# A change to a kernel

A Trainium2 kernel in Tile. Each change is traced through the code before it is run; then its result is given, and at the end why.

## The inputs

From the reference program:

~~~python
D_MODEL = 1024
BATCH = 1
SEQ = 1024
DEPTH = 1
DEC_BATCH = 8
DEC_SEQ = 8
PAST_LEN = 8192
PAGE_SIZE = 128
N_META = 16
D_CONV = D_MODEL
D_POOL = D_MODEL
CONV_WIDTH = 31
POOL_WINDOWS = (2, 4, 8, 16)
N_POOL_GROUPS = len(POOL_WINDOWS)
POOL_GROUP = D_POOL // N_POOL_GROUPS
POOL_MAX = max(POOL_WINDOWS)
CONV_BUF = CONV_WIDTH - 1
POOL_BUF = POOL_MAX - 1
RMS_EPS = 1e-6
LN_EPS = 1e-5
SPLITS = (D_CONV, D_CONV, D_CONV, D_POOL, D_POOL, D_MODEL, D_MODEL)
D_IN = sum(SPLITS)
kernel_name = "gated_conformer_conv_multiscale_pool_decoder_step"
_drawn_inputs = setup_inputs
def setup_inputs(seed: int = 0) -> dict:
    key = jax.random.key(seed)
    ks = jax.random.split(key, 20)
    f32 = jnp.float32
    nrm = lambda k, s, sc: jax.random.normal(k, s, f32) * sc
    return {
        'x_prompt': nrm(ks[0], (BATCH, SEQ, D_MODEL), 1.0),
        'x_sample': nrm(ks[1], (DEC_BATCH, DEC_SEQ, D_MODEL), 1.0),
        'state_conv': nrm(ks[2], (DEPTH, DEC_BATCH, CONV_BUF, D_CONV), 0.5),
        'state_pool': nrm(ks[3], (DEPTH, DEC_BATCH, POOL_BUF, D_POOL), 1.0),
        'meta_tokens': nrm(ks[4], (N_META, D_MODEL), 1.0),
        'norm_g': 1.0 + nrm(ks[5], (DEPTH, D_MODEL), 0.1),
        'w_in': nrm(ks[6], (DEPTH, D_MODEL, D_IN), D_MODEL ** -0.5),
        'conv_w': nrm(ks[7], (DEPTH, CONV_WIDTH, D_CONV), CONV_WIDTH ** -0.5),
        'conv_b': nrm(ks[8], (DEPTH, D_CONV), 0.01),
        'ln_g': 1.0 + nrm(ks[9], (DEPTH, D_CONV), 0.1),
        'ln_b': nrm(ks[10], (DEPTH, D_CONV), 0.01),
        'w_conv_out': nrm(ks[11], (DEPTH, D_CONV, D_MODEL), D_CONV ** -0.5),
        'w_pool_mix': nrm(ks[12], (DEPTH, N_POOL_GROUPS, POOL_GROUP, POOL_GROUP), POOL_GROUP ** -0.5),
        'pool_scale': 1.0 + nrm(ks[13], (DEPTH, D_POOL), 0.1),
        'w_pool_out': nrm(ks[14], (DEPTH, D_POOL, D_MODEL), D_POOL ** -0.5),
        'w_out': nrm(ks[15], (DEPTH, D_MODEL, D_MODEL), D_MODEL ** -0.5),
        'final_g': 1.0 + nrm(ks[16], (D_MODEL,), 0.1),
    }
def setup_inputs(seed=0):
    import zlib
    import numpy as np
    out = dict(_drawn_inputs(seed))
    spreads = {}
    factors = {'conv_b': 8.0, 'ln_b': 30.904}
    for name, (base, spread) in spreads.items():
        noise = np.random.default_rng([zlib.crc32(name.encode()), seed]).standard_normal(out[name].shape)
        drawn = base * np.exp(spread * noise) if base else spread * noise
        out[name] = __import__('jax').numpy.asarray(drawn.astype(out[name].dtype))
    for name, factor in factors.items():
        out[name] = (out[name] * factor).astype(out[name].dtype)
    return out
~~~

## The kernel

This version passes the check below.

~~~python
from contextlib import ExitStack
import concourse.bass as bass
import concourse.tile as tile
from concourse import mybir
from concourse._compat import with_exitstack
F32 = mybir.dt.float32
F32R = mybir.dt.float32r
AF = mybir.ActivationFunctionType
ALU = mybir.AluOpType
P = 128
D = 1024
NK = D // P
META = 16
SEQ = 1024
TP = META + SEQ
DB, DS = 8, 8
TS = DB * DS
TALL = TP + TS
N1 = TALL // 3
SKIP = 12
T2 = TALL - SKIP
N2 = T2 // 3
TP2 = TP - SKIP
CW = 31
CB = CW - 1
PB = 15
EW = CB + TP + DB * (CB + DS)
PW = TP + DB * (PB + DS)
WINDOWS = (2, 4, 8, 16)
RMS_EPS = 1e-6
LN_EPS = 1e-5
NSLOT = 38
CONV_LATER = 4000
VG, GG, SG, PG, PSG, GAG, GBG = (8 * i for i in range(7))
OFF_NG, OFF_CB, OFF_LG, OFF_LB, OFF_PS, OFF_CW = 0, 8, 16, 24, 32, 40
NPAR = 40 + NK * CW
@with_exitstack
def hybrid_trunk_kernel(
    ctx: ExitStack,
    tc: tile.TileContext,
    xT: bass.AP,
    xres: bass.AP,
    sconv: bass.AP,
    spool: bass.AP,
    par: bass.AP,
    fg: bass.AP,
    w_in: bass.AP,
    w_co: bass.AP,
    w_mix: bass.AP,
    w_po: bass.AP,
    w_out: bass.AP,
    y_prompt: bass.AP,
    y_sample: bass.AP,
    o_cp: bass.AP,
    o_pp: bass.AP,
    o_cs: bass.AP,
    o_ps: bass.AP,
):
    nc = tc.nc
    act, dve, pe, pool, sp = nc.scalar, nc.vector, nc.tensor, nc.gpsimd, nc.sync
    const = ctx.enter_context(tc.tile_pool(name="const", bufs=1))
    wp = ctx.enter_context(tc.tile_pool(name="wp", bufs=3))
    sl = ctx.enter_context(tc.tile_pool(name="sl", bufs=NSLOT))
    sm = ctx.enter_context(tc.tile_pool(name="sm", bufs=2))
    dram = ctx.enter_context(tc.tile_pool(name="dram", bufs=1, space=bass.MemoryType.DRAM))
    ps3 = ctx.enter_context(tc.tile_pool(name="ps3", bufs=2, space=bass.MemoryType.PSUM))
    ps1 = ctx.enter_context(tc.tile_pool(name="ps1", bufs=2, space=bass.MemoryType.PSUM))
    def slot(name, n=T2, dt=F32):
        return sl.tile([P, n], dt, tag="slot", name=name, bufs=NSLOT, padded_shape=[P, TALL])
    def bank3(name):
        return ps3.tile([P, 3, 512], F32, tag="bank3", name=name)
    pv = const.tile([P, NPAR], F32, name="pv")
    ones = const.tile([P, P], F32, name="ones")
    eps_r = const.tile([P, 1], F32, name="eps_r")
    eps_l = const.tile([P, 1], F32, name="eps_l")
    dve.memset(ones, 1.0 / D)
    dve.memset(eps_r, RMS_EPS)
    dve.memset(eps_l, LN_EPS)
    def col(off, i):
        return pv[:, off + i : off + i + 1]
    def split(dst_h, dst_l, src):
        act.copy(dst_h, src)
        dve.tensor_tensor(dst_l, src, dst_h.bitcast(F32), ALU.subtract)
    def load_w(src, name):
        raw = wp.tile([P, NK, P], F32, tag="raw", name=f"raw_{name}", bufs=2)
        sp.dma_start(out=raw, in_=src)
        h = wp.tile([P, NK, P], F32R, tag="wh", name=f"wh_{name}")
        l = wp.tile([P, NK, P], F32R, tag="wl", name=f"wl_{name}")
        split(h, l, raw)
        return h, l
    def gemm(out, w, xs, c0, n, ns=range(3), nk=NK, m0=0):
        wh, wl = w
        xh, xl = xs
        for k in range(nk):
            for i, (a, b) in enumerate(((wh, xh), (wh, xl), (wl, xh))):
                for j in ns:
                    pe.matmul(
                        out[:, j, :n],
                        a[:, k, m0 : m0 + P],
                        b[k][:, c0 + j * n : c0 + (j + 1) * n],
                        start=(k == 0 and i == 0),
                        stop=(k == nk - 1 and i == 2),
                    )
    def v3(ap, n):
        return ap.rearrange("p (a b) -> p a b", b=n)
    def refine(r, a, t):
        dve.tensor_tensor(t, r, r, ALU.mult)
        dve.scalar_tensor_tensor(t, t, -0.5, a, ALU.mult, ALU.mult)
        dve.scalar_tensor_tensor(r, t, 1.5, r, ALU.add, ALU.mult)
    sp.dma_start(out=pv, in_=par)
    w_first = [load_w(w_in[PG + j], f"p{j}") for j in range(2)]
    xs = [slot(f"x{k}", TALL) for k in range(NK)]
    hh = [slot(f"hh{k}", TALL, F32R) for k in range(NK)]
    hl = [slot(f"hl{k}", TALL, F32R) for k in range(NK)]
    for j in range(3):
        c = slice(j * N1, (j + 1) * N1)
        for k in range(NK):
            sp.dma_start(out=xs[k][:, c], in_=xT[k, :, c])
    out_first = [bank3(f"pp{j}") for j in range(2)]
    for j in range(3):
        c = slice(j * N1, (j + 1) * N1)
        ss = ps1.tile([P, 512], F32, tag="ps1", name=f"ss{j}")
        for k in range(NK):
            sq = slot(f"sq{j}_{k}", N1)
            act.activation(sq, xs[k][:, c], AF.Square)
            pe.matmul(ss[:, :N1], ones, sq, start=(k == 0), stop=(k == NK - 1))
        a = slot(f"ms{j}", N1)
        r = slot(f"rs{j}", N1)
        t = slot(f"rt{j}", N1)
        dve.tensor_scalar(a, ss[:, :N1], RMS_EPS, None, ALU.add)
        act.activation(r, a, AF.Sqrt)
        dve.reciprocal(r, r)
        refine(r, a, t)
        for k in range(NK):
            dve.scalar_tensor_tensor(xs[k][:, c], xs[k][:, c], col(OFF_NG, k), r, ALU.mult, ALU.mult)
            split(hh[k][:, c], hl[k][:, c], xs[k][:, c])
        for i in range(2):
            gemm(out_first[i], w_first[i], (hh, hl), 0, N1, ns=(j,))
    hx = (hh, hl)
    q = ([], [])
    st = ctx.enter_context(ExitStack())
    stp = st.enter_context(tc.tile_pool(name="stp", bufs=2))
    def pool_in(j, ps, pooled):
        e = stp.tile([P, PW], F32, tag="pe", name=f"pe{j}")
        es = e[:, TP:].rearrange("p (b t) -> p b t", t=PB + DS)
        stg = stp.tile([P, DB, PB], F32, tag="pst", name=f"pst{j}")
        sp.dma_start(out=stg, in_=spool[j])
        pool.tensor_copy(es[:, :, :PB], stg)
        act.copy(v3(e[:, : 2 * N1], N1), ps[:, :2, :N1])
        act.copy(e[:, 2 * N1 : TP], ps[:, 2, : TP - 2 * N1])
        act.copy(es[:, :, PB:], v3(ps[:, 2, TP - 2 * N1 : N1], DS))
        sp.dma_start(out=o_pp[j], in_=e[:, TP - PB : TP])
        sp.dma_start(out=o_ps[j], in_=es[:, :, DS:])
        w = WINDOWS[j // 2]
        s, d = e, 1
        while d < w:
            s2 = stp.tile([P, PW], F32, tag="pwin", name=f"pw{j}_{d}")
            lo = 2 * d - 1
            dve.tensor_tensor(s2[:, lo:], s[:, lo:], s[:, lo - d : PW - d], ALU.add)
            s, d = s2, 2 * d
        dst = slot(f"pool{j}")
        ss_ = s[:, TP:].rearrange("p (b t) -> p b t", t=PB + DS)
        if w > SKIP + 1:
            lo = w - 1
            dve.memset(dst[:, : lo - SKIP], 0.0)
        else:
            lo = SKIP
        dve.scalar_tensor_tensor(dst[:, lo - SKIP : TP2], s[:, lo:TP], 1.0 / w, e[:, lo:TP], ALU.mult, ALU.subtract)
        dve.scalar_tensor_tensor(v3(dst[:, TP2:], DS), ss_[:, :, PB:], 1.0 / w, es[:, :, PB:], ALU.mult, ALU.subtract)
        h, l = slot(f"poolh{j}", dt=F32R), slot(f"pooll{j}", dt=F32R)
        split(h, l, dst)
        pooled[0].append(h)
        pooled[1].append(l)
    for g in range(4):
        pooled = ([], [])
        for j in (2 * g, 2 * g + 1):
            if g == 0:
                ps = out_first[j]
            else:
                w = load_w(w_in[PG + j], f"p{j}")
                ps = bank3(f"pp{j}")
                gemm(ps, w, hx, 0, N1)
            pool_in(j, ps, pooled)
        mraw = wp.tile([P, 2, 2 * P], F32, tag="raw", name=f"mraw{g}", bufs=2)
        sp.dma_start(out=mraw, in_=w_mix[g])
        wm = [wp.tile([P, 2, 2 * P], F32R, tag=f"m{x}", name=f"m{x}{g}", bufs=1) for x in "hl"]
        split(wm[0], wm[1], mraw)
        for i in range(2):
            j = 2 * g + i
            w = load_w(w_in[PSG + j], f"ps{j}")
            ps = bank3(f"pps{j}")
            gemm(ps, w, hx, SKIP, N2)
            gate = slot(f"gate{j}")
            act.activation(v3(gate, N2), ps[:, :, :N2], AF.Silu)
            ps = bank3(f"pmix{j}")
            gemm(ps, wm, pooled, 0, N2, nk=2, m0=i * P)
            dve.scalar_tensor_tensor(
                v3(gate, N2), ps[:, :, :N2], col(OFF_PS, j), v3(gate, N2), ALU.mult, ALU.mult
            )
            h, l = slot(f"qh{j}", dt=F32R), slot(f"ql{j}", dt=F32R)
            split(h, l, gate)
            q[0].append(h)
            q[1].append(l)
    d_brb = dram.tile([NK, P, T2], F32, name="d_brb")
    d_sga = dram.tile([NK, P, T2], F32, name="d_sga")
    d_sgb = dram.tile([NK, P, T2], F32, name="d_sgb")
    for d in range(NK):
        w = load_w(w_po[d], f"po{d}")
        ps = bank3(f"ppo{d}")
        gemm(ps, w, q, 0, N2)
        o = slot(f"brb{d}")
        act.copy(v3(o, N2), ps[:, :, :N2])
        act.dma_start(out=d_brb[d], in_=o)
    st.close()
    stc = ctx.enter_context(tc.tile_pool(name="stc", bufs=2))
    conv = []
    csum = slot("csum")
    def conv_chunk(i, e):
        es = e[:, CB + TP :].rearrange("p (b t) -> p b t", t=CB + DS)
        c = slot(f"c{i}")
        cp, cs = c[:, :TP2], v3(c[:, TP2:], DS)
        for k in range(CW):
            wk = col(OFF_CW, i * CW + k)
            sp_, ss_ = e[:, SKIP + k : TP + k], es[:, :, k : k + DS]
            if k == 0:
                act.activation(cp, sp_, AF.Identity, bias=col(OFF_CB, i), scale=wk)
                act.activation(cs, ss_, AF.Identity, bias=col(OFF_CB, i), scale=wk)
            else:
                dve.scalar_tensor_tensor(cp, sp_, wk, cp, ALU.mult, ALU.add)
                dve.scalar_tensor_tensor(cs, ss_, wk, cs, ALU.mult, ALU.add)
        conv.append(c)
        if i == 1:
            dve.tensor_tensor(csum, conv[0], conv[1], ALU.add)
        elif i > 1:
            dve.tensor_tensor(csum, csum, c, ALU.add)
    for i in range(NK):
        w = load_w(w_in[GG + i], f"g{i}")
        ps = bank3(f"pg{i}")
        gemm(ps, w, hx, 0, N1)
        sg = slot(f"sg{i}", TALL)
        act.activation(v3(sg, N1), ps[:, :, :N1], AF.Sigmoid)
        w = load_w(w_in[VG + i], f"v{i}")
        ps = bank3(f"pv{i}")
        gemm(ps, w, hx, 0, N1)
        e = stc.tile([P, EW], F32, tag="ce", name=f"ce{i}")
        es = e[:, CB + TP :].rearrange("p (b t) -> p b t", t=CB + DS)
        stg = stc.tile([P, DB, CB], F32, tag="cst", name=f"cst{i}")
        sp.dma_start(out=stg, in_=sconv[i])
        pool.memset(e[:, :CB], 0.0)
        pool.tensor_copy(es[:, :, :CB], stg)
        dve.tensor_tensor(v3(e[:, CB : CB + 2 * N1], N1), ps[:, :2, :N1], v3(sg[:, : 2 * N1], N1), ALU.mult)
        dve.tensor_tensor(e[:, CB + 2 * N1 : CB + TP], ps[:, 2, : TP - 2 * N1], sg[:, 2 * N1 : TP], ALU.mult)
        dve.tensor_tensor(es[:, :, CB:], v3(ps[:, 2, TP - 2 * N1 : N1], DS), v3(sg[:, TP:], DS), ALU.mult)
        sp.dma_start(out=o_cp[i], in_=e[:, TP : TP + CB])
        sp.dma_start(out=o_cs[i], in_=es[:, :, DS:])
        keep = tc.cur_priority
        tc.cur_priority = keep + CONV_LATER
        conv_chunk(i, e)
        tc.cur_priority = keep
    def gate_block(d, base, dst, name):
        w = load_w(w_in[base + d], f"{name}{d}")
        ps = bank3(f"p{name}{d}")
        gemm(ps, w, hx, SKIP, N2)
        o = slot(f"{name}o{d}")
        act.activation(v3(o, N2), ps[:, :, :N2], AF.Sigmoid)
        act.dma_start(out=dst[d], in_=o)
    for d in range(NK):
        gate_block(d, GAG, d_sga, "ga")
    for d in range(6):
        gate_block(d, GBG, d_sgb, "gb")
    ps = bank3("pmean")
    for j in range(3):
        pe.matmul(ps[:, j, :N2], ones, csum[:, j * N2 : (j + 1) * N2], start=True, stop=True)
    mean = slot("mean")
    act.copy(v3(mean, N2), ps[:, :, :N2])
    vsum = slot("vsum")
    for i in range(NK):
        dve.tensor_tensor(conv[i], conv[i], mean, ALU.subtract)
        if i == 0:
            act.activation(vsum, conv[i], AF.Square)
        else:
            sq = slot(f"csq{i}")
            act.activation(sq, conv[i], AF.Square)
            dve.tensor_tensor(vsum, vsum, sq, ALU.add)
    for d in range(6, NK):
        gate_block(d, GBG, d_sgb, "gb")
    ps = bank3("pvar")
    for j in range(3):
        pe.matmul(ps[:, j, :N2], ones, vsum[:, j * N2 : (j + 1) * N2], start=True, stop=True)
    var, rstd, tmp = slot("var"), slot("rstd"), slot("tmp")
    dve.tensor_scalar(v3(var, N2), ps[:, :, :N2], LN_EPS, None, ALU.add)
    act.activation(rstd, var, AF.Sqrt)
    dve.reciprocal(rstd, rstd)
    refine(rstd, var, tmp)
    for i in range(NK):
        dve.tensor_tensor(conv[i], conv[i], rstd, ALU.mult)
        act.activation(conv[i], conv[i], AF.Silu, bias=col(OFF_LB, i), scale=col(OFF_LG, i))
    cx = ([], [])
    for i in range(NK):
        w = load_w(w_in[SG + i], f"s{i}")
        ps = bank3(f"psl{i}")
        gemm(ps, w, hx, SKIP, N2)
        sa = slot(f"sa{i}")
        act.activation(v3(sa, N2), ps[:, :, :N2], AF.Silu)
        dve.tensor_tensor(sa, sa, conv[i], ALU.mult)
        h, l = slot(f"cxh{i}", dt=F32R), slot(f"cxl{i}", dt=F32R)
        split(h, l, sa)
        cx[0].append(h)
        cx[1].append(l)
    mx = ([], [])
    for d in range(NK):
        w = load_w(w_co[d], f"co{d}")
        t = slot(f"t{d}")
        sga, sgb = slot(f"lga{d}"), slot(f"lgb{d}")
        sp.dma_start(out=t, in_=d_brb[d])
        sp.dma_start(out=sgb, in_=d_sgb[d])
        sp.dma_start(out=sga, in_=d_sga[d])
        dve.tensor_tensor(t, t, sgb, ALU.mult)
        ps = bank3(f"pco{d}")
        gemm(ps, w, cx, 0, N2)
        dve.tensor_tensor(v3(sga, N2), ps[:, :, :N2], v3(sga, N2), ALU.mult)
        dve.tensor_tensor(sga, sga, t, ALU.add)
        h, l = slot(f"mxh{d}", dt=F32R), slot(f"mxl{d}", dt=F32R)
        split(h, l, sga)
        mx[0].append(h)
        mx[1].append(l)
    wo = ([], [])
    for k in range(NK):
        raw = wp.tile([P, D], F32, tag="raw", name=f"raw_wo{k}", bufs=2)
        sp.dma_start(out=raw, in_=w_out[k])
        if k < 3:
            h = wp.tile([P, D], F32R, tag="wh", name=f"wh_wo{k}")
            l = wp.tile([P, D], F32R, tag="wl", name=f"wl_wo{k}")
        else:
            h, l = slot(f"woh{k}", D, F32R), slot(f"wol{k}", D, F32R)
        split(h, l, raw)
        wo[0].append(h)
        wo[1].append(l)
    fgb = slot("fgb", D)
    sp.dma_start(out=fgb, in_=fg.to_broadcast([P, D]))
    for i in range(9):
        lo = META - SKIP + i * P
        r0 = 0
        if i == 8:
            lo, r0 = T2 - P, P - TS
        xr = slot(f"xr{i}", D)
        sp.dma_start(out=xr[r0:], in_=xres[i * P : i * P + P - r0])
        ps = bank3(f"pwo{i}")
        for k in range(NK):
            for s, (a, b) in enumerate(((mx[0], wo[0]), (mx[0], wo[1]), (mx[1], wo[0]))):
                for n in range(2):
                    pe.matmul(
                        ps[:, n, :],
                        a[k][:, lo : lo + P],
                        b[k][:, n * 512 : (n + 1) * 512],
                        start=(k == 0 and s == 0),
                        stop=(k == NK - 1 and s == 2),
                    )
        dve.tensor_tensor(v3(xr[r0:], 512), ps[r0:, :2, :], v3(xr[r0:], 512), ALU.add)
        junk = slot(f"junk{i}", D)
        s4 = sm.tile([P, 4], F32, tag="s4", name=f"s4_{i}")
        a, r, t, u = (s4[r0:, x : x + 1] for x in range(4))
        act.activation(junk[r0:], xr[r0:], AF.Square, accum_out=a)
        dve.tensor_scalar(a, a, 1.0 / D, RMS_EPS, ALU.mult, ALU.add)
        act.activation(r, a, AF.Sqrt)
        dve.reciprocal(r, r)
        refine(r, a, t)
        dve.scalar_tensor_tensor(xr[r0:], xr[r0:], r, fgb[r0:], ALU.mult, ALU.mult)
        dst = y_sample if i == 8 else y_prompt[i * P : (i + 1) * P]
        sp.dma_start(out=dst, in_=xr[r0:])
_INS = ["xT", "xres", "sconv", "spool", "par", "fg", "w_in", "w_co", "w_mix", "w_po", "w_out"]
_OUTS = [(SEQ, D), (TS, D), (NK, P, CB), (NK, P, PB), (NK, P, DB, CB), (NK, P, DB, PB)]
def kernel(**inputs):
    import numpy as np
    import concourse.bacc as bacc
    from concourse.bass_utils import run_bass_kernel_spmd
    g = {k: np.asarray(v) for k, v in inputs.items()}
    def blocks(w):
        return np.ascontiguousarray(w.reshape(NK, P, -1, P).transpose(2, 1, 0, 3))
    def cols(v):
        return v.reshape(NK, P).T
    toks = np.concatenate([g["x_prompt"][0], g["x_sample"].reshape(TS, D)], axis=0)
    x_all = np.concatenate([g["meta_tokens"], toks], axis=0)
    data = {
        "xT": np.ascontiguousarray(x_all.T).reshape(NK, P, TALL),
        "xres": np.ascontiguousarray(toks),
        "sconv": np.ascontiguousarray(g["state_conv"][0].reshape(DB, CB, NK, P).transpose(2, 3, 0, 1)),
        "spool": np.ascontiguousarray(g["state_pool"][0].reshape(DB, PB, NK, P).transpose(2, 3, 0, 1)),
        "par": np.ascontiguousarray(
            np.concatenate(
                [
                    cols(g["norm_g"][0]),
                    cols(g["conv_b"][0]),
                    cols(g["ln_g"][0]),
                    cols(g["ln_b"][0]),
                    cols(g["pool_scale"][0]),
                    g["conv_w"][0].reshape(CW, NK, P).transpose(2, 1, 0).reshape(P, NK * CW),
                ],
                axis=1,
            )
        ),
        "fg": np.ascontiguousarray(g["final_g"].reshape(1, D)),
        "w_in": blocks(g["w_in"][0]),
        "w_co": blocks(g["w_conv_out"][0]),
        "w_mix": np.ascontiguousarray(g["w_pool_mix"][0].reshape(4, 2, P, 2 * P).transpose(0, 2, 1, 3)),
        "w_po": blocks(g["w_pool_out"][0]),
        "w_out": np.ascontiguousarray(g["w_out"][0]).reshape(NK, P, D),
    }
    nc = bacc.Bacc("TRN2", target_bir_lowering=False, num_devices=1, dynamic_dma_scratch_size=1024)
    arrays, args = {}, []
    for name in _INS:
        a = data[name]
        arrays[f"in_{name}"] = a
        args.append(nc.dram_tensor(f"in_{name}", a.shape, mybir.dt.from_np(a.dtype), kind="ExternalInput").ap())
    for i, shape in enumerate(_OUTS):
        args.append(nc.dram_tensor(f"out_{i}", shape, F32, kind="ExternalOutput").ap())
    with tile.TileContext(nc) as tc:
        hybrid_trunk_kernel(tc, *args)
    r = run_bass_kernel_spmd(nc, [arrays], core_ids=[0]).results[0]
    o = [np.asarray(r[f"out_{i}"]) for i in range(len(_OUTS))]
    return (
        o[0].reshape(1, SEQ, D),
        o[1].reshape(DB, DS, D),
        np.ascontiguousarray(o[2].transpose(2, 0, 1)).reshape(1, 1, CB, D),
        np.ascontiguousarray(o[3].transpose(2, 0, 1)).reshape(1, 1, PB, D),
        np.ascontiguousarray(o[4].transpose(2, 3, 0, 1)).reshape(1, DB, CB, D),
        np.ascontiguousarray(o[5].transpose(2, 3, 0, 1)).reshape(1, DB, PB, D),
    )
~~~

## The check

Each version is built for the chip and then run in the instruction-level simulator with its race detector on. The run must end, and the outputs must be finite and agree with the reference within bounds. A version can fail by a data race, a semaphore race, a deadlock, NaN or inf, wrong values, a read of memory that it has not written, or a refusal by the build. The simulator fills memory that was never written with NaN and refuses most reads of bytes that still belong to an earlier tile. Tile gives a tile its slot at its first write; tiles of one tag take their slots in the order in which the code first writes them, while other ready work may be reordered; a deadlock over slots is found when the kernel is built.

## Change 1, to the kernel above

~~~diff
--- before.py
+++ after.py
@@ -1,4 +1,4 @@
-from contextlib import ExitStack
+from contextlib import ExitStack, contextmanager
 import concourse.bass as bass
 import concourse.tile as tile
 from concourse import mybir
@@ -31,6 +31,8 @@
 LN_EPS = 1e-5
 NSLOT = 38
 CONV_LATER = 4000
+NX = 4
+ORDER = "c0 b0 b1 c1 b2 b3 c2 b4 b5 b6 b7 c3 a0 a1 c4 a2 a3 c5 a4 a5 c6 a6 a7 c7 s0 s1 s2 s3"
 VG, GG, SG, PG, PSG, GAG, GBG = (8 * i for i in range(7))
 OFF_NG, OFF_CB, OFF_LG, OFF_LB, OFF_PS, OFF_CW = 0, 8, 16, 24, 32, 40
 NPAR = 40 + NK * CW
@@ -44,6 +46,7 @@
     spool: bass.AP,
     par: bass.AP,
     fg: bass.AP,
+    idn: bass.AP,
     w_in: bass.AP,
     w_co: bass.AP,
     w_mix: bass.AP,
@@ -70,24 +73,34 @@
     def bank3(name):
         return ps3.tile([P, 3, 512], F32, tag="bank3", name=name)
     pv = const.tile([P, NPAR], F32, name="pv")
+    ident = const.tile([P, P], F32, name="ident")
     ones = const.tile([P, P], F32, name="ones")
-    eps_r = const.tile([P, 1], F32, name="eps_r")
-    eps_l = const.tile([P, 1], F32, name="eps_l")
-    dve.memset(ones, 1.0 / D)
-    dve.memset(eps_r, RMS_EPS)
-    dve.memset(eps_l, LN_EPS)
+    pool.memset(ones, 1.0 / D)
     def col(off, i):
         return pv[:, off + i : off + i + 1]
     def split(dst_h, dst_l, src):
         act.copy(dst_h, src)
         dve.tensor_tensor(dst_l, src, dst_h.bitcast(F32), ALU.subtract)
-    def load_w(src, name):
+    def load_w(src, name, between=None):
         raw = wp.tile([P, NK, P], F32, tag="raw", name=f"raw_{name}", bufs=2)
-        sp.dma_start(out=raw, in_=src)
         h = wp.tile([P, NK, P], F32R, tag="wh", name=f"wh_{name}")
         l = wp.tile([P, NK, P], F32R, tag="wl", name=f"wl_{name}")
-        split(h, l, raw)
+        if between:
+            cuts = (slice(0, NK // 2), slice(NK // 2, NK))
+        else:
+            cuts = (slice(0, NK),)
+        for i, c in enumerate(cuts):
+            if i:
+                between()
+            sp.dma_start(out=raw[:, c], in_=src[:, c])
+            split(h[:, c], l[:, c], raw[:, c])
         return h, l
+    @contextmanager
+    def later():
+        keep = tc.cur_priority
+        tc.cur_priority = keep + CONV_LATER
+        yield
+        tc.cur_priority = keep
     def gemm(out, w, xs, c0, n, ns=range(3), nk=NK, m0=0):
         wh, wl = w
         xh, xl = xs
@@ -107,36 +120,84 @@
         dve.tensor_tensor(t, r, r, ALU.mult)
         dve.scalar_tensor_tensor(t, t, -0.5, a, ALU.mult, ALU.mult)
         dve.scalar_tensor_tensor(r, t, 1.5, r, ALU.add, ALU.mult)
-    sp.dma_start(out=pv, in_=par)
-    w_first = [load_w(w_in[PG + j], f"p{j}") for j in range(2)]
-    xs = [slot(f"x{k}", TALL) for k in range(NK)]
-    hh = [slot(f"hh{k}", TALL, F32R) for k in range(NK)]
-    hl = [slot(f"hl{k}", TALL, F32R) for k in range(NK)]
-    for j in range(3):
-        c = slice(j * N1, (j + 1) * N1)
-        for k in range(NK):
-            sp.dma_start(out=xs[k][:, c], in_=xT[k, :, c])
-    out_first = [bank3(f"pp{j}") for j in range(2)]
-    for j in range(3):
-        c = slice(j * N1, (j + 1) * N1)
-        ss = ps1.tile([P, 512], F32, tag="ps1", name=f"ss{j}")
-        for k in range(NK):
-            sq = slot(f"sq{j}_{k}", N1)
-            act.activation(sq, xs[k][:, c], AF.Square)
-            pe.matmul(ss[:, :N1], ones, sq, start=(k == 0), stop=(k == NK - 1))
-        a = slot(f"ms{j}", N1)
-        r = slot(f"rs{j}", N1)
-        t = slot(f"rt{j}", N1)
-        dve.tensor_scalar(a, ss[:, :N1], RMS_EPS, None, ALU.add)
+    def inverse_root(ssum, n, eps, name):
+        tiles = [min(i * P, n - P) for i in range((n + P - 1) // P)]
+        nt = len(tiles)
+        ps = ps1.tile([P, 512], F32, tag="ps1", name=f"pst_{name}")
+        for i, lo in enumerate(tiles):
+            pe.matmul(ps[:, 2 * i : 2 * i + 2], ssum[:, lo : lo + P], ones[:, :2], start=True, stop=True)
+        a, r, t = (sm.tile([P, 2 * nt], F32, tag=f"ir{x}", name=f"ir{x}_{name}", bufs=1) for x in "art")
+        dve.tensor_scalar(a, ps[:, : 2 * nt], eps, None, ALU.add)
         act.activation(r, a, AF.Sqrt)
         dve.reciprocal(r, r)
         refine(r, a, t)
+        out = slot(f"ir_{name}", n)
+        for g in range(0, nt, 4):
+            ps = ps1.tile([P, 512], F32, tag="ps1", name=f"pb_{name}{g}")
+            part = tiles[g : g + 4]
+            dg = slot(f"dg_{name}{g}", 4 * P)
+            for i, lo in enumerate(part):
+                d = dg[:, i * P : (i + 1) * P]
+                dve.tensor_scalar(d, ident, r[:, 2 * (g + i) : 2 * (g + i) + 1], D, ALU.mult, ALU.mult)
+                pe.matmul(ps[:, i * P : (i + 1) * P], ones, d, start=True, stop=True)
+            if len(part) == 4:
+                act.copy(out[:, part[0] : part[0] + 512], ps)
+            else:
+                for i, lo in enumerate(part):
+                    act.copy(out[:, lo : lo + P], ps[:, i * P : (i + 1) * P])
+        return out
+    xs = [slot(f"x{k}", TALL) for k in range(NK)]
+    xg = tuple([slot(f"xg{s}{k}", TALL, F32R) for k in range(NK)] for s in "hl")
+    tri = [slice(j * N1, (j + 1) * N1) for j in range(3)]
+    def load_x(j, ks):
+        for k in ks:
+            sp.dma_start(out=xs[k][:, tri[j]], in_=xT[k, :, tri[j]])
+    sp.dma_start(out=pv, in_=par)
+    w_first = [load_w(w_in[PG], "p0", lambda: load_x(0, range(2)))]
+    load_x(0, range(2, NK))
+    w_first.append(load_w(w_in[PG + 1], "p1"))
+    load_x(1, range(NK))
+    load_x(2, range(NK))
+    sp.dma_start(out=ident, in_=idn)
+    out_first = [bank3(f"pp{j}") for j in range(2)]
+    xsum = slot("xsum", TALL)
+    for j in range(3):
+        c = tri[j]
         for k in range(NK):
-            dve.scalar_tensor_tensor(xs[k][:, c], xs[k][:, c], col(OFF_NG, k), r, ALU.mult, ALU.mult)
-            split(hh[k][:, c], hl[k][:, c], xs[k][:, c])
+            h, l = xg[0][k][:, c], xg[1][k][:, c]
+            act.mul(h, xs[k][:, c], col(OFF_NG, k))
+            dve.scalar_tensor_tensor(l, xs[k][:, c], col(OFF_NG, k), h.bitcast(F32), ALU.mult, ALU.subtract)
         for i in range(2):
-            gemm(out_first[i], w_first[i], (hh, hl), 0, N1, ns=(j,))
-    hx = (hh, hl)
+            gemm(out_first[i], w_first[i], xg, 0, N1, ns=(j,))
+        for k in range(NK):
+            if k == 0:
+                act.activation(xsum[:, c], xs[k][:, c], AF.Square)
+            else:
+                sq = slot(f"xsq{j}_{k}", N1)
+                act.activation(sq, xs[k][:, c], AF.Square)
+                dve.tensor_tensor(xsum[:, c], xsum[:, c], sq, ALU.add)
+    raws = []
+    def keep_raw(j, ps):
+        raw = slot(f"rawp{j}", TALL)
+        act.copy(v3(raw, N1), ps[:, :, :N1])
+        raws.append(raw)
+    for j in range(2):
+        keep_raw(j, out_first[j])
+    w = load_w(w_in[PG + 2], "p2")
+    rms = inverse_root(xsum, TALL, RMS_EPS, "x")
+    for j in range(2, NX):
+        if j > 2:
+            w = load_w(w_in[PG + j], f"p{j}")
+        ps = bank3(f"pp{j}")
+        gemm(ps, w, xg, 0, N1)
+        keep_raw(j, ps)
+    hx = ([], [])
+    for k in range(NK):
+        dve.scalar_tensor_tensor(xs[k], xs[k], col(OFF_NG, k), rms, ALU.mult, ALU.mult)
+        h, l = slot(f"hh{k}", TALL, F32R), slot(f"hl{k}", TALL, F32R)
+        split(h, l, xs[k])
+        hx[0].append(h)
+        hx[1].append(l)
     q = ([], [])
     st = ctx.enter_context(ExitStack())
     stp = st.enter_context(tc.tile_pool(name="stp", bufs=2))
@@ -146,9 +207,13 @@
         stg = stp.tile([P, DB, PB], F32, tag="pst", name=f"pst{j}")
         sp.dma_start(out=stg, in_=spool[j])
         pool.tensor_copy(es[:, :, :PB], stg)
-        act.copy(v3(e[:, : 2 * N1], N1), ps[:, :2, :N1])
-        act.copy(e[:, 2 * N1 : TP], ps[:, 2, : TP - 2 * N1])
-        act.copy(es[:, :, PB:], v3(ps[:, 2, TP - 2 * N1 : N1], DS))
+        if j < NX:
+            dve.tensor_tensor(e[:, :TP], raws[j][:, :TP], rms[:, :TP], ALU.mult)
+            dve.tensor_tensor(es[:, :, PB:], v3(raws[j][:, TP:], DS), v3(rms[:, TP:], DS), ALU.mult)
+        else:
+            act.copy(v3(e[:, : 2 * N1], N1), ps[:, :2, :N1])
+            act.copy(e[:, 2 * N1 : TP], ps[:, 2, : TP - 2 * N1])
+            act.copy(es[:, :, PB:], v3(ps[:, 2, TP - 2 * N1 : N1], DS))
         sp.dma_start(out=o_pp[j], in_=e[:, TP - PB : TP])
         sp.dma_start(out=o_ps[j], in_=es[:, :, DS:])
         w = WINDOWS[j // 2]
@@ -174,9 +239,8 @@
     for g in range(4):
         pooled = ([], [])
         for j in (2 * g, 2 * g + 1):
-            if g == 0:
-                ps = out_first[j]
-            else:
+            ps = None
+            if j >= NX:
                 w = load_w(w_in[PG + j], f"p{j}")
                 ps = bank3(f"pp{j}")
                 gemm(ps, w, hx, 0, N1)
@@ -184,14 +248,17 @@
         mraw = wp.tile([P, 2, 2 * P], F32, tag="raw", name=f"mraw{g}", bufs=2)
         sp.dma_start(out=mraw, in_=w_mix[g])
         wm = [wp.tile([P, 2, 2 * P], F32R, tag=f"m{x}", name=f"m{x}{g}", bufs=1) for x in "hl"]
-        split(wm[0], wm[1], mraw)
-        for i in range(2):
-            j = 2 * g + i
+        gates = []
+        for j in (2 * g, 2 * g + 1):
             w = load_w(w_in[PSG + j], f"ps{j}")
             ps = bank3(f"pps{j}")
             gemm(ps, w, hx, SKIP, N2)
             gate = slot(f"gate{j}")
             act.activation(v3(gate, N2), ps[:, :, :N2], AF.Silu)
+            gates.append(gate)
+        split(wm[0], wm[1], mraw)
+        for i, gate in enumerate(gates):
+            j = 2 * g + i
             ps = bank3(f"pmix{j}")
             gemm(ps, wm, pooled, 0, N2, nk=2, m0=i * P)
             dve.scalar_tensor_tensor(
@@ -201,20 +268,12 @@
             split(h, l, gate)
             q[0].append(h)
             q[1].append(l)
-    d_brb = dram.tile([NK, P, T2], F32, name="d_brb")
-    d_sga = dram.tile([NK, P, T2], F32, name="d_sga")
-    d_sgb = dram.tile([NK, P, T2], F32, name="d_sgb")
-    for d in range(NK):
-        w = load_w(w_po[d], f"po{d}")
-        ps = bank3(f"ppo{d}")
-        gemm(ps, w, q, 0, N2)
-        o = slot(f"brb{d}")
-        act.copy(v3(o, N2), ps[:, :, :N2])
-        act.dma_start(out=d_brb[d], in_=o)
     st.close()
     stc = ctx.enter_context(tc.tile_pool(name="stc", bufs=2))
+    d_sga = dram.tile([NK, P, T2], F32, name="d_sga")
+    d_tb = dram.tile([NK, P, T2], F32, name="d_tb")
     conv = []
-    csum = slot("csum")
+    csum = []
     def conv_chunk(i, e):
         es = e[:, CB + TP :].rearrange("p (b t) -> p b t", t=CB + DS)
         c = slot(f"c{i}")
@@ -229,11 +288,14 @@
                 dve.scalar_tensor_tensor(cp, sp_, wk, cp, ALU.mult, ALU.add)
                 dve.scalar_tensor_tensor(cs, ss_, wk, cs, ALU.mult, ALU.add)
         conv.append(c)
-        if i == 1:
-            dve.tensor_tensor(csum, conv[0], conv[1], ALU.add)
-        elif i > 1:
-            dve.tensor_tensor(csum, csum, c, ALU.add)
-    for i in range(NK):
+    def conv_sum(lo, hi):
+        for i in range(lo, hi):
+            if i == 1:
+                csum.append(slot("csum"))
+                dve.tensor_tensor(csum[0], conv[0], conv[1], ALU.add)
+            elif i > 1:
+                dve.tensor_tensor(csum[0], csum[0], conv[i], ALU.add)
+    def glu(i):
         w = load_w(w_in[GG + i], f"g{i}")
         ps = bank3(f"pg{i}")
         gemm(ps, w, hx, 0, N1)
@@ -253,24 +315,40 @@
         dve.tensor_tensor(es[:, :, CB:], v3(ps[:, 2, TP - 2 * N1 : N1], DS), v3(sg[:, TP:], DS), ALU.mult)
         sp.dma_start(out=o_cp[i], in_=e[:, TP : TP + CB])
         sp.dma_start(out=o_cs[i], in_=es[:, :, DS:])
-        keep = tc.cur_priority
-        tc.cur_priority = keep + CONV_LATER
-        conv_chunk(i, e)
-        tc.cur_priority = keep
-    def gate_block(d, base, dst, name):
+        with later():
+            conv_chunk(i, e)
+            if i >= 3:
+                conv_sum(0 if i == 3 else i, i + 1)
+    def gate_block(d, base, name):
         w = load_w(w_in[base + d], f"{name}{d}")
         ps = bank3(f"p{name}{d}")
         gemm(ps, w, hx, SKIP, N2)
         o = slot(f"{name}o{d}")
         act.activation(v3(o, N2), ps[:, :, :N2], AF.Sigmoid)
-        act.dma_start(out=dst[d], in_=o)
-    for d in range(NK):
-        gate_block(d, GAG, d_sga, "ga")
-    for d in range(6):
-        gate_block(d, GBG, d_sgb, "gb")
+        return o
+    def branch_b(d):
+        o = gate_block(d, GBG, "gb")
+        w = load_w(w_po[d], f"po{d}")
+        ps = bank3(f"ppo{d}")
+        gemm(ps, w, q, 0, N2)
+        dve.tensor_tensor(v3(o, N2), ps[:, :, :N2], v3(o, N2), ALU.mult)
+        act.dma_start(out=d_tb[d], in_=o)
+    def gate_a(d):
+        act.dma_start(out=d_sga[d], in_=gate_block(d, GAG, "ga"))
+    sa = []
+    def silu_path(i):
+        w = load_w(w_in[SG + i], f"s{i}")
+        ps = bank3(f"psl{i}")
+        gemm(ps, w, hx, SKIP, N2)
+        o = slot(f"sa{i}")
+        act.activation(v3(o, N2), ps[:, :, :N2], AF.Silu)
+        sa.append(o)
+    steps = {"c": glu, "b": branch_b, "a": gate_a, "s": silu_path}
+    for step in ORDER.split():
+        steps[step[0]](int(step[1]))
     ps = bank3("pmean")
     for j in range(3):
-        pe.matmul(ps[:, j, :N2], ones, csum[:, j * N2 : (j + 1) * N2], start=True, stop=True)
+        pe.matmul(ps[:, j, :N2], ones, csum[0][:, j * N2 : (j + 1) * N2], start=True, stop=True)
     mean = slot("mean")
     act.copy(v3(mean, N2), ps[:, :, :N2])
     vsum = slot("vsum")
@@ -282,46 +360,30 @@
             sq = slot(f"csq{i}")
             act.activation(sq, conv[i], AF.Square)
             dve.tensor_tensor(vsum, vsum, sq, ALU.add)
-    for d in range(6, NK):
-        gate_block(d, GBG, d_sgb, "gb")
-    ps = bank3("pvar")
-    for j in range(3):
-        pe.matmul(ps[:, j, :N2], ones, vsum[:, j * N2 : (j + 1) * N2], start=True, stop=True)
-    var, rstd, tmp = slot("var"), slot("rstd"), slot("tmp")
-    dve.tensor_scalar(v3(var, N2), ps[:, :, :N2], LN_EPS, None, ALU.add)
-    act.activation(rstd, var, AF.Sqrt)
-    dve.reciprocal(rstd, rstd)
-    refine(rstd, var, tmp)
+    for i in range(4, NK):
+        silu_path(i)
+    rstd = inverse_root(vsum, T2, LN_EPS, "c")
+    cx = ([], [])
     for i in range(NK):
         dve.tensor_tensor(conv[i], conv[i], rstd, ALU.mult)
         act.activation(conv[i], conv[i], AF.Silu, bias=col(OFF_LB, i), scale=col(OFF_LG, i))
-    cx = ([], [])
-    for i in range(NK):
-        w = load_w(w_in[SG + i], f"s{i}")
-        ps = bank3(f"psl{i}")
-        gemm(ps, w, hx, SKIP, N2)
-        sa = slot(f"sa{i}")
-        act.activation(v3(sa, N2), ps[:, :, :N2], AF.Silu)
-        dve.tensor_tensor(sa, sa, conv[i], ALU.mult)
+        dve.tensor_tensor(conv[i], conv[i], sa[i], ALU.mult)
         h, l = slot(f"cxh{i}", dt=F32R), slot(f"cxl{i}", dt=F32R)
-        split(h, l, sa)
+        split(h, l, conv[i])
         cx[0].append(h)
         cx[1].append(l)
     mx = ([], [])
     for d in range(NK):
         w = load_w(w_co[d], f"co{d}")
-        t = slot(f"t{d}")
-        sga, sgb = slot(f"lga{d}"), slot(f"lgb{d}")
-        sp.dma_start(out=t, in_=d_brb[d])
-        sp.dma_start(out=sgb, in_=d_sgb[d])
-        sp.dma_start(out=sga, in_=d_sga[d])
-        dve.tensor_tensor(t, t, sgb, ALU.mult)
+        t, ga = slot(f"t{d}"), slot(f"lga{d}")
+        sp.dma_start(out=t, in_=d_tb[d])
+        sp.dma_start(out=ga, in_=d_sga[d])
         ps = bank3(f"pco{d}")
         gemm(ps, w, cx, 0, N2)
-        dve.tensor_tensor(v3(sga, N2), ps[:, :, :N2], v3(sga, N2), ALU.mult)
-        dve.tensor_tensor(sga, sga, t, ALU.add)
+        dve.tensor_tensor(v3(ga, N2), ps[:, :, :N2], v3(ga, N2), ALU.mult)
+        dve.tensor_tensor(ga, ga, t, ALU.add)
         h, l = slot(f"mxh{d}", dt=F32R), slot(f"mxl{d}", dt=F32R)
-        split(h, l, sga)
+        split(h, l, ga)
         mx[0].append(h)
         mx[1].append(l)
     wo = ([], [])
@@ -368,7 +430,7 @@
         dve.scalar_tensor_tensor(xr[r0:], xr[r0:], r, fgb[r0:], ALU.mult, ALU.mult)
         dst = y_sample if i == 8 else y_prompt[i * P : (i + 1) * P]
         sp.dma_start(out=dst, in_=xr[r0:])
-_INS = ["xT", "xres", "sconv", "spool", "par", "fg", "w_in", "w_co", "w_mix", "w_po", "w_out"]
+_INS = ["xT", "xres", "sconv", "spool", "par", "fg", "idn", "w_in", "w_co", "w_mix", "w_po", "w_out"]
 _OUTS = [(SEQ, D), (TS, D), (NK, P, CB), (NK, P, PB), (NK, P, DB, CB), (NK, P, DB, PB)]
 def kernel(**inputs):
     import numpy as np
@@ -400,6 +462,7 @@
             )
         ),
         "fg": np.ascontiguousarray(g["final_g"].reshape(1, D)),
+        "idn": np.eye(P, dtype=np.float32),
         "w_in": blocks(g["w_in"][0]),
         "w_co": blocks(g["w_conv_out"][0]),
         "w_mix": np.ascontiguousarray(g["w_pool_mix"][0].reshape(4, 2, P, 2 * P).transpose(0, 2, 1, 3)),
~~~

### Trace

1. The diff, in order.
   - Imports and constants: `contextmanager`, `NX = 4`, `ORDER`.
   - Arguments: a new input `idn` between `fg` and `w_in`. Const pool: `ident` is added, `eps_r` and `eps_l` go, and `ones` is set by `pool.memset`.
   - `load_w`: optional halves with `between`. `later()` wraps the priority.
   - `inverse_root`: tags `ps1`, `ira`, `irr`, `irt`, slots `dg_*` and `ir_*`.
   - Prologue: unnormalised `xg` (16 slots), `xsum`, `raws`, then `hx`.
   - `pool_in`: scales `raws[j]` by `rms` for j < 4. The group loop computes both gates before the mix and splits `mraw` later.
   - Main part: `d_brb` and `d_sgb` give way to `d_tb`. `glu`, `branch_b`, `gate_a` and `silu_path` are run by `ORDER`.
   - Tail: `inverse_root` on `vsum`, and `conv[i]` multiplied by `sa[i]`. `_INS` and `data` gain `idn`.

2. Input binding. `_INS` reads `"par", "fg", "idn", "w_in"`, and the signature has the same order. `data["idn"]` is a [128,128] fp32 eye, matching `ident`. `sp.dma_start(out=ident, in_=idn)` precedes the first `tensor_scalar(d, ident, ...)`. A search for `eps_r` and `eps_l` finds no remaining reader, since the last loop uses `RMS_EPS` as an immediate.

3. SBUF bytes per partition, rounded to 32.
   - Slots: 38 x 4416 = 167808. `raw`, `wh` and `wl`: 8 x 4096 = 32768. `mh` and `ml`: 4096.
   - `stp`: 4 x 4896 + 2 x 480 = 20544. `stc` is smaller (2 x 5504 + 2 x 960 = 12928) and opens after `st.close()`.
   - Const: 1152 + 512 + 512 = 2176. `sm`: 2 x 32 + 3 x 96 = 352.
   - The sum is 227744; the old version has 227008. The Trainium skill's SBUF page gives 224 KiB = 229376 active. If the scratch is the 1024 bytes given to `Bacc`, 228352 remain, 608 above the sum. Tight, but it fits on that reading.
   - PSUM: `bank3` 2 x 3 plus `ps1` 2 = 8 banks, unchanged.

4. `load_w(w_in[PG], "p0", lambda: load_x(0, range(2)))`. The cuts are 0:4 and 4:8 of the NK axis. Both halves of `raw`, `h` and `l` are written before `gemm` reads k = 0..7. `load_x(0, range(2, NK))` and two full calls cover all 24 pieces of `xs`. Is any x piece loaded twice or missed? No: j=0 is 2 + 6, and j=1 and j=2 are 8 each.

5. The `xg` values. `act.mul(h, xs[k][:, c], col(OFF_NG, k))` rounds x·g to F32R, and the DVE line stores x·g − h in `l`. The scale is a [128,1] operand, which the ScalarE page allows. The product is W applied to x·g without the root, and the root depends on the token only, so multiplying the output columns by `rms` later is exact algebra. `out_first[i]` accumulates bank j with `ns=(j,)`, starting at k=0, i=0 and stopping at k=7, i=2; each bank has its own group.

6. `inverse_root(xsum, TALL, ...)`.
   - Tiles: (1104+127)//128 = 9. They start at 0, 128, ..., 896, and the last at min(1024, 976) = 976.
   - Each matmul takes stationary `ssum[:, lo:lo+128]` and moving `ones[:, :2]`, giving tokens on partitions and the mean in two equal columns. Columns 0..17 are written, and exactly `ps[:, :18]` is read.
   - Does `start=True` nine times in one bank damage earlier columns? The PSUM page says that it clears bits and leaves data. Nothing accumulates later, so the earlier columns stand.
   - `refine` is elementwise over [128,18] with fully written `a` and `r`; `t` is written first.

7. The broadcast. `d = ident * r[:, 2(g+i)] * D` is a diagonal, and `ones` transposed times it gives (1/1024)·1024·r[q] on every partition. One pointer scalar beside one immediate is used; the DVE page's shared-dtype rule concerns two pointers.
   - g=0 copies out 0:512 from four written blocks, and g=4 copies 512:1024.
   - g=8 has one tile and copies 976:1104 from `ps[:, 0:128]`. Columns 976..1023 are rewritten with equal values. Unwritten `dg` columns 128:512 are never read.
   - For T2 = 1092 the last tile starts at 964 and ends at 1092. Coverage is whole in both calls.

8. `ps1` has two buffers for `pst`, `pb0`, `pb4`, `pb8`. `pst` frees after the DVE add, and each `pb` frees after its ACT copy. `out_first` holds both `bank3` buffers meanwhile; do they block? `keep_raw` for j=0,1 needs only slots, and `inverse_root` uses `ps1`, so neither waits on `bank3`.

9. Slots in the prologue. `xs` 8, `xg` 16 and `xsum` 1 make 25, plus short `xsq`. With `rawp0` and `rawp1` it is 27, then `dg` and `ir_x`. After `xsum` goes and `rawp2`, `rawp3` arrive: 8+16+4+1 = 29. `hh`/`hl` want 16 more, 45 against 38. Does this close a cycle? The `xg` slots free after the p3 gemm, which needs only its weights and a bank. `rawp3` precedes `hh0` in tag order and has its slot. Each `xs[k]` also frees after its split. The wait ends.

10. `raws` in `pool_in`: for j=0..3, `raws[j][:, :1040]` fills `e[:, :TP]`, and columns 1040:1104 as 8 x 8 fill `es[:, :, 15:]`. `pool.tensor_copy` writes the other 15, so every byte of `e` has a writer. For j >= 4 `ps` is real and `hx` normalised.

11. `raw` tag with bufs=2: `mraw`, then `raw_ps0`, `raw_ps1`, with `mraw` read only afterwards. Could `raw_ps1` wait for `mraw` for ever? `raw_ps0` frees its buffer after its split and slots come from a free pool. The `mraw` split does not depend on `raw_ps1` either, needing only `mh`/`ml` from the previous mix. No cycle.

12. Slots at g=3: hx 16, q 12, pooled 4, gates 2 = 34. `qh6`, `ql6` make 36; `gate6` goes, and two more make 37. The limit holds.

13. Main order. hx 16 + q 16 = 32. c0, c1, c2 make 35 through b7, with three slots for `sg` and `gbo`, which free after the multiply or the DMA. The late-priority first write of `c0` must precede `gbo0`, but it needs only `e0`, the bias and a slot. `ce` has two buffers, so `e2` waits for conv chunk 0, which needs no PSUM and no later slot.
   After b7 q leaves. `csum` is first written after c3 by `conv_sum(0, 4)`, adding 1, 2 and 3; then each i from 4 to 7 adds once. All eight are summed in order.
   `ORDER` holds c0..c7, b0..b7, a0..a7 and s0..s3 once each, and s4..s7 follow, so `sa[i]` matches i.

14. Tail. `branch_b` stores pool-out times sigmoid in `d_tb[d]`. The later load is of the same DRAM tile, so Tile orders it by semaphore, and `ga * pco + t` equals the old sum. Slots before `cx`: hx 16, conv 8, sa 8, `vsum` 1 = 33. hx leaves after s7; conv 8 + sa 8 + rstd 1 + cx 16 is 33. Last `mx` step: cx 16 + 14 + 2 + 2 = 34. `wo` adds 10 after cx drains.

15. Forecast. Nothing found leads to a failure. The riskiest new access is the repeated `start=True` writing of one `ps1` bank in `inverse_root`, closed by `stop=True` on each matmul and by clearing that touches bits only. The remaining doubts are the 608-byte SBUF margin and whether the builder takes `act.mul` with a column and the integer `D` as a scalar. A pass is expected.

Verdict before the run: it passes the check (chance of passing: 84 in 100).

### Result

The version passed the check.

## Why change 1 passed

A near version was refused by the build:

~~~text
ValueError: Not enough space for pool "stp" with 20.0625 kb per partition, max_allocated=0 in MemoryType.SB. There was 18 kb per partition left
  Pool allocated at kernel.py:204
  line 482, in kernel: hybrid_trunk_kernel(tc, *args)
~~~

From that version to this one:

~~~diff
--- before.py
+++ after.py
@@ -76,7 +76,5 @@
     ident = const.tile([P, P], F32, name="ident")
     ones = const.tile([P, P], F32, name="ones")
-    one = const.tile([P, P], F32, name="one")
     pool.memset(ones, 1.0 / D)
-    pool.memset(one, 1.0)
     def col(off, i):
         return pv[:, off + i : off + i + 1]
@@ -138,8 +136,9 @@
             ps = ps1.tile([P, 512], F32, tag="ps1", name=f"pb_{name}{g}")
             part = tiles[g : g + 4]
+            dg = slot(f"dg_{name}{g}", 4 * P)
             for i, lo in enumerate(part):
-                dg = sm.tile([P, P], F32, tag="dg", name=f"dg_{name}{g + i}", bufs=4)
-                dve.tensor_scalar(dg, ident, r[:, 2 * (g + i) : 2 * (g + i) + 1], None, ALU.mult)
-                pe.matmul(ps[:, i * P : (i + 1) * P], one, dg, start=True, stop=True)
+                d = dg[:, i * P : (i + 1) * P]
+                dve.tensor_scalar(d, ident, r[:, 2 * (g + i) : 2 * (g + i) + 1], D, ALU.mult, ALU.mult)
+                pe.matmul(ps[:, i * P : (i + 1) * P], ones, d, start=True, stop=True)
             if len(part) == 4:
                 act.copy(out[:, part[0] : part[0] + 512], ps)
~~~

The place most likely to break was SBUF space when `stp` is allocated, and the message names that pool. It needs 20.0625 kb: 4 x 4896 + 2 x 480 = 20544 bytes. The near version had 18 kb left, 18432 bytes, so it was 2112 short.

The lines that differ free 2560 bytes. The constant `one` took 512, and `dg = sm.tile([P, P], F32, tag="dg", ..., bufs=4)` took 4 x 512 = 2048. That leaves 20992 bytes, so `stp` fits with 448 to spare. The deciding rule, from the message, is that a pool must fit in what the open pools leave.

`dg = slot(f"dg_{name}{g}", 4 * P)` needs 2048 bytes inside a 4416-byte slot of the existing 38, so it reserves nothing new. Dropping `one` stays exact because `ones` holds 1/1024 and the diagonal is multiplied by `D` = 1024. Each block of `ps` therefore still receives r[q], both factors being powers of two. Repeated `start=True` in one bank is harmless: the Trainium skill's PSUM page says that the bits are cleared and the data stays, and each block is a single matmul.

On a chip. No chip run of this version is shown, and a pass in the simulator leaves that open.

The trace in hindsight. Step 3 decided it: it summed the pools, found `stp` at 20544 bytes, as the message prints, and judged the total tight but fitting. Its limit was a guess: "228352 remain, 608 above the sum". The other pools take 227744 - 20544 = 207200 bytes; with 20992 left the limit is 228192 and the margin 448, likely, if the printed 18 kb is exact. The missing 160 bytes are not explained by printed lines.

Step 15 named the repeated `start=True` as the riskiest access, while the near version broke on space, which it listed as a doubt. The pass settles its doubts on the margin, on `act.mul` with a column and on the integer `D`, for the build and simulator.

To carry over. When a change adds constants or staging tiles beside a large slot pool, add up all open pools in bytes at each later pool's allocation, and count a tile placed in an existing slot tag as no new space if it fits inside that tag's slot.
